# A change to a kernel

A Trainium2 kernel in Tile. Each change is traced through the code before it is run; then its result is given, and at the end why.

## The inputs

From the reference program:

~~~python
D_MODEL = 1024
BATCH = 1
SEQ = 256
DEPTH = 2
HEAD_DIM = 64
DSA_HEADS = 4
DSA_TOPK = 256
IDX_HEADS = 8
IDX_DIM = 32
FOX_HEADS = 6
NSA_HEADS = 6
NSA_KV_GROUPS = 2
NSA_HPG = NSA_HEADS // NSA_KV_GROUPS
NSA_CMP_LEN = 32
NSA_CMP_STRIDE = 16
NSA_SEL_BLOCK = 64
NSA_SEL_N = 16
NSA_WINDOW = 512
NSA_Q_BLOCK = 64
Q_BLOCK = 128
ROPE_THETA = 10000.0
LN_EPS = 1e-5
ALPHA = (2.0 * DEPTH) ** 0.25
BETA = (8.0 * DEPTH) ** -0.25
DSA_W = DSA_HEADS * HEAD_DIM
FOX_W = FOX_HEADS * HEAD_DIM
NSA_W = NSA_HEADS * HEAD_DIM
NSA_KV_W = NSA_KV_GROUPS * HEAD_DIM
MIX_W = DSA_W + FOX_W + NSA_W
IN_WIDTH = sum(w for _, w in IN_SPLITS)
MIX_WIDTH = D_MODEL
CONV_WIDTH = MIX_WIDTH // 2
CONV_GROUPS = 4
CONV_WIN = 31
DN_WIDTH = MIX_WIDTH - CONV_WIDTH
DN_HEADS = 4
DN_HEAD_DIM = DN_WIDTH // DN_HEADS
SHORT_CONV = 4
CHUNK = 64
D_FF_DENSE = 2816
N_EXPERTS = 8
TOP_K = 2
D_FF_EXPERT = 3584
N_DENSE = (DEPTH + 1) // 2
N_MOE = DEPTH // 2
DEEPNORM_ALPHA = (2 * DEPTH) ** 0.25
def setup_inputs(seed=0):
    out = dict(first_inputs(seed))
    for name, value in second_inputs(seed + 1).items():
        if name != "x":
            out[name + "_2"] = value
    return out
def setup_inputs(seed=0):
    import zlib
    import numpy as np
    out = dict(_drawn_inputs(seed))
    spreads = {}
    factors = {'b_ada': 8.0,
     'cmp_pe': 8.0,
     'ln_g': 2.718,
     'ln_b': 2.946,
     'conv_dw_b_2': 5.875,
     'conv_ln_g_2': 5.596,
     'conv_ln_b_2': 7.428,
     'out_norm_g_2': 8.0}
    for name, (base, spread) in spreads.items():
        noise = np.random.default_rng([zlib.crc32(name.encode()), seed]).standard_normal(out[name].shape)
        drawn = base * np.exp(spread * noise) if base else spread * noise
        out[name] = __import__('jax').numpy.asarray(drawn.astype(out[name].dtype))
    for name, factor in factors.items():
        out[name] = (out[name] * factor).astype(out[name].dtype)
    return out
~~~

## The kernel

This version passes the check below. Parts that the changes do not touch are left out, as marked.

~~~python
import math
from contextlib import ExitStack, contextmanager
from itertools import chain, product
import numpy as np
import concourse.bass as bass
import concourse.tile as tile
from concourse import mybir
from concourse._compat import with_exitstack
F32 = mybir.dt.float32
F32R = mybir.dt.float32r
BF = mybir.dt.bfloat16
I32 = mybir.dt.int32
AF = mybir.ActivationFunctionType
ALU = mybir.AluOpType
AX = mybir.AxisListType
PSUM = bass.MemoryType.PSUM
T = 256
D = 1024
KC = 8
UNIT = 2048
ALPHA = 4.0 ** 0.25
LN_EPS = 1e-5
NEG = -1e30
NE = 8
FF = 2816
FFE = 3584
NH = 22
SPLITS = (("dsa_q", 256), ("dsa_k", 64), ("dsa_v", 64), ("idx_q", 256), ("idx_k", 32), ("idx_w", 8),
# ... lines 29 to 31 left out
def _cols():
    at, off = {}, 0
    for name, w in SPLITS:
        at[name] = np.arange(off, off + w)
        off += w
    return at
def _nsa_pairs():
    return np.concatenate([np.concatenate([np.arange(j * 64, j * 64 + 64), np.arange((3 + j) * 64, (3 + j) * 64 + 64)])
                           for j in range(3)])
def _mix_order():
    return np.concatenate([np.arange(256), 640 + _nsa_pairs(), np.arange(256, 640)])
TM = {"R0": ("iq",), "R1": ("dk", "ik", "iw", "ff", "ng", "dv", "pad"), "R2": ("dq",), "R3": ("nq0", "nq1"),
      "R4": ("nq2", "ks"), "R5": ("kw", "vs"), "V0": ("fv0", "fv1"), "V1": ("fv2", "vw")}
WIN_UNITS = (("R1",), ("R0",), ("R2",), ("kc", "vc"), ("g0", "g1"), ("R5",), ("R4",), ("R3",), ("g2", "g3"), ("V1",),
             ("g4", "g5"), ("fk0", "fq0"), ("V0",), ("fk1", "fq1"), ("g6", "g7"), ("fk2", "fq2"))
def _win_cols(n):
    c = _cols()
    if n in TM:
        return np.concatenate([_win_cols(m) for m in TM[n]])
    if n[0] == "g":
        return c["gate"][_mix_order()[int(n[1]) * 128:int(n[1]) * 128 + 128]]
    name = {"iq": "idx_q", "dk": "dsa_k", "ik": "idx_k", "iw": "idx_w", "ff": "fox_f", "ng": "nsa_g", "dv": "dsa_v",
            "dq": "dsa_q", "fv": "fox_v", "fk": "fox_k", "fq": "fox_q", "nq": "nsa_q", "pa": "dsa_v"}.get(n[:2], "nsa_" + n)
    a = c[name]
    if n[:2] == "nq":
        a = a[_nsa_pairs()]
    return a[int(n[2]) * 128:int(n[2]) * 128 + 128] if n[-1].isdigit() else a
DN_FM = ("cv0", "cg0", "cv1", "cg1", "cv2", "cg2", "cv3", "cg3", "k0", "k1", "k2", "k3", "q0", "q1", "q2", "q3",
         "v0", "v1", "v2", "v3")
def _dn_cols(n):
    base = {"cv": 0, "cg": 512, "q": 1024, "k": 1536, "v": 2048, "z": 2560}[n[:-1]]
    return np.arange(base + int(n[-1]) * 128, base + int(n[-1]) * 128 + 128)
LEAD = ("ident", "stri", "iota", "before")
def _consts():
# ... lines 66 to 79 left out
    same = (p[:, None] // 64) == (p[None, :] // 64)
# ... lines 81 to 99 left out
    f["iota"] = np.tile(np.arange(128)[None, :], (128, 1))
# ... lines 101 to 103 left out
    f["before"] = np.tile(lo.reshape(1, 64), (128, 1))
    off, at, parts = 0, {}, []
    for k, v in sorted(f.items(), key=lambda i: i[0] not in LEAD):
        at[k] = (off, v.shape[1])
# ... lines 108 to 110 left out
CONST, CAT = _consts()
NLEAD = sum(CAT[k][1] for k in LEAD)
PC = {}
# ... lines 114 to 120 left out
NPC = _off
def _pack(i):
# ... lines 123 to 126 left out
    rep = lambda v: np.tile(v.reshape(1, -1), (128, 1))
# ... lines 128 to 142 left out
    def fm(w):
        k, n = w.shape
        b = w.reshape(k // 128, 128, n // 128, 128).transpose(1, 2, 0, 3)
        return np.ascontiguousarray(b)
    def tm(w):
        return w.reshape(8, 128, 256).transpose(1, 0, 2).reshape(128, UNIT)
    def km(w):
        return np.ascontiguousarray(w.reshape(-1, 2, 128, 1024).transpose(0, 2, 1, 3)).reshape(-1, 128, UNIT)
    for l in range(2):
        w = a["w_ada"][l]
        ws = w[:, :2048].reshape(8, 128, 4, 2, 256).transpose(3, 0, 2, 1, 4).reshape(8, 8, 128, 256)
        wg = w[:, 2048:].reshape(8, 128, 4, 256).transpose(0, 2, 1, 3).reshape(4, 8, 128, 256)
        w = np.concatenate([ws, wg]).transpose(0, 2, 1, 3)
        out[f"ada{l}"] = np.ascontiguousarray(w).reshape(12, 128, UNIT)
        w = a["w_in"][l]
        us = []
        for u in WIN_UNITS:
            if u[0] in TM:
                us.append(tm(w[:, _win_cols(u[0])]))
            else:
                us.append(fm(w[:, np.concatenate([_win_cols(n) for n in u])]).reshape(128, UNIT))
        out[f"win{l}"] = np.stack(us)
        out[f"wout{l}"] = km(a["w_out"][l][_mix_order()])
        c1 = a["cmp_w1"][l].reshape(2, 2, 16, 64, 64)
        c1 = c1.transpose(1, 3, 0, 2, 4).reshape(128, UNIT)
        out[f"cw1{l}"] = np.ascontiguousarray(c1)
        c2 = a["cmp_w2"][l].transpose(1, 0, 2)
        out[f"cw2{l}"] = np.ascontiguousarray(np.concatenate([c2, c2], 2)).reshape(64, 256)
        w = a["w_in_2"][l]
        us = [tm(w[:, 2560 + 256 * u:2816 + 256 * u]) for u in range(2)]
        us += [fm(w[:, np.concatenate([_dn_cols(DN_FM[2 * u]), _dn_cols(DN_FM[2 * u + 1])])]).reshape(128, UNIT)
               for u in range(10)]
        out[f"din{l}"] = np.stack(us)
# ... lines 176 to 178 left out
    g, u = fm(wg).reshape(128, NH, 1024), fm(wu).reshape(128, NH, 1024)
    out["ffu"] = np.ascontiguousarray(np.stack([g, u], 2).transpose(1, 0, 2, 3)).reshape(NH, 128, UNIT)
    for i in range(2):
        cs = slice(i * 128, i * 128 + 128)
        out["ffu"][i] = tm(np.concatenate([wg[:, cs], wu[:, cs]], 1))
    out["ffd"] = km(a["ffn_w_down_2"][0])
    for n in ("gate", "up"):
        w = a[f"moe_w_{n}_2"][0].reshape(8, 2, 4, 128, 7, 512)
        out["m" + n] = np.ascontiguousarray(w.transpose(0, 4, 1, 3, 2, 5)).reshape(8, 7, 2, 128, UNIT)
    w = a["moe_w_down_2"][0].reshape(8, 7, 2, 2, 128, 1024)
    out["mdown"] = np.ascontiguousarray(w.transpose(0, 1, 2, 4, 3, 5)).reshape(8, 7, 2, 128, UNIT)
    return out
class Net:
    def __init__(self, ctx, tc, d):
        self.tc, self.nc, self.d = tc, tc.nc, d
        nc = self.nc
        pool = lambda n, b, **k: ctx.enter_context(tc.tile_pool(name=n, bufs=b, **k))
# ... lines 196 to 199 left out
        self.px = pool("px", 1)
        self.sm = pool("small", 4)
        self.ps = pool("ps", 1, space=PSUM)
        self.lead = self.cp.tile([128, NLEAD], F32, name="lead")
        self.c = {k: self.lead[:, o:o + w] for k, (o, w) in CAT.items() if k in LEAD}
        self.ident = self.c["ident"]
        self.router = self.cp.tile([128, KC * NE], F32, name="router")
        self.ones = self.cp.tile([128, 128], F32, name="ones")
        self.half = self.cp.tile([128, 1], F32, name="half")
        nc.gpsimd.memset(self.ones, 1.0)
        nc.vector.memset(self.half, -0.5)
    def constants(self, pool):
        nc = self.nc
        self.pre = pool
        self.const = pool.tile([128, CONST.shape[1] - NLEAD], F32, name="const")
        self.pcol = pool.tile([128, NPC], F32, name="pcol")
        self.c.update({k: self.const[:, o - NLEAD:o - NLEAD + w] for k, (o, w) in CAT.items() if k not in LEAD})
        self.pc = {k: self.pcol[:, o:o + w] for k, (o, w) in PC.items()}
        self.identb = pool.tile([128, 128], BF, name="identb")
        self.mask = pool.tile([128, 128], BF, name="mask")
        self.maskc = pool.tile([128, 128], BF, name="maskc")
        self.mean512 = pool.tile([128, 128], F32, name="mean512")
        self.onecol = pool.tile([128, 8, 8], F32, name="onecol")
        self.eps = {}
        for n, v in (("ln", LN_EPS), ("l2", 1e-6)):
            self.eps[n] = pool.tile([128, 1], F32, name="eps_" + n)
# ... lines 226 to 230 left out
    def load_consts(self):
        nc, d = self.nc, self.d
        nc.sync.dma_start(self.const, d["const"][:, NLEAD:])
        nc.sync.dma_start(self.pcol, d["pcol"])
        nc.sync.dma_start(self.router, d["router"])
        nc.vector.tensor_copy(self.identb, self.ident)
        nc.vector.tensor_copy(self.mask, self.c["causal"])
        nc.vector.tensor_copy(self.maskc, self.c["cneg"])
    @contextmanager
    def ahead(self, n):
        tc = self.tc
        p = tc.cur_priority
        tc.cur_priority = max(0, p - n)
        yield
        tc.cur_priority = p + 1
    @contextmanager
    def lane(self, name, base):
        tc = self.tc
        p = tc.cur_priority
        tc.cur_priority = max(self.lanes.get(name, 0), base)
        yield
        self.lanes[name] = tc.cur_priority
        tc.cur_priority = p
    def onehot(self, r):
        return self.ident[:, r:r + 1].to_broadcast([128, 128])
    def psum(self, tag="mm"):
        return self.ps.tile([128, 512], F32, name=tag, tag=tag, bufs={"mm": 4, "s": 2}.get(tag, 1))
    def raw_unit(self, src):
        spare = bool(self.spare)
        r = self.spare.pop(0) if spare else None
        if r is None:
            r = self.raw.tile([128, UNIT], F32, name="raw")
        i = self.nc.sync.dma_start(r, src)
        self.after(i, self.load if spare else None)
        self.load = i
        return r
    def after(self, ins, prev):
        if prev is not None:
            info = mybir.DependencyInfo(mybir.DependencyClass.NoSync, mybir.DependencyReason.DATA)
            self.tc.add_manual_dep(ins.ins, prev.ins.name, info, reason="order")
    def weights(self, src, ahead=3000, hold=None, scale=None, pieces=(0,)):
        nc = self.nc
        with self.ahead(ahead):
# ... lines 274 to 277 left out
            h = self.whi.tile([128, UNIT], F32R, name="whi")
            lo = self.wlo.tile([128, UNIT], F32R, name="wlo")
            for i in pieces:
                v = slice(i * UNIT // len(pieces), (i + 1) * UNIT // len(pieces))
                a = nc.scalar.copy(h[:, v], r[:, v])
                b = nc.vector.tensor_tensor(lo[:, v], r[:, v], h[:, v].bitcast(F32), op=ALU.subtract)
# ... lines 284 to 286 left out
    def fm_chunk(self, out, h, lo, xh, xl, off, kcs, start=True, stop=True):
        nc = self.nc
        n = len(kcs)
        for i, k in enumerate(kcs):
            w = h[:, off + i * 128:off + i * 128 + 128]
            nc.tensor.matmul(out, w, xh[:, k], start=start and i == 0, stop=False)
            nc.tensor.matmul(out, w, xl[:, k], start=False, stop=False)
        for i, k in enumerate(kcs):
            nc.tensor.matmul(out, lo[:, off + i * 128:off + i * 128 + 128], xh[:, k], start=False,
                             stop=stop and i == n - 1)
    def fm_pair(self, src, xh, xl, tag="mm"):
        h, lo = self.weights(src)
        ps = self.psum(tag).rearrange("p (c t) -> p c t", c=2)
        for c in range(2):
            self.fm_chunk(ps[:, c], h, lo, xh, xl, c * 1024, range(KC))
        return ps
    def tm_first(self, srcs, xh, xl):
        w = [self.weights(s, hold=(None, None)) for s in srcs]
        ps = [self.psum().rearrange("p (b n) -> p b n", b=2) for _ in srcs]
        for tb in range(2):
            for (h, lo), p in zip(w, ps):
                self.tm_block(p[:, tb], h, lo, xh, xl, tb, True)
        return ps
    def tm_block(self, out, h, lo, xh, xl, tb, follow=False):
        nc = self.nc
        ts = slice(tb * 128, tb * 128 + 128)
        n = 0
        for a, b in ((xh, h), (xh, lo), (xl, h)) if follow else ((xh, h), (xl, h), (xh, lo)):
            for k in range(KC):
                nc.tensor.matmul(out, a[:, k, ts], b[:, k * 256:k * 256 + 256], start=n == 0, stop=n == 3 * KC - 1)
                n += 1
    def tm_unit(self, src, xh, xl, tag="mm"):
        h, lo = self.weights(src)
        ps = self.psum(tag).rearrange("p (b n) -> p b n", b=2)
        for tb in range(2):
            self.tm_block(ps[:, tb], h, lo, xh, xl, tb)
        return ps
    def onto(self, ps, w, yh, yl, j, tb, c, last):
        nc = self.nc
        ts = slice(tb * 128, tb * 128 + 128)
        h, lo = w
        mm = lambda a, b, end=False: nc.tensor.matmul(ps, a, b, start=False, stop=end, skip_group_check=True)
        for i in range(2):
            k, cs = 2 * j + i, slice(i * 1024 + c * 512, i * 1024 + c * 512 + 512)
            mm(yh[:, k, ts], h[:, cs])
            mm(yh[:, k, ts], lo[:, cs])
            mm(yl[:, k, ts], h[:, cs], last and i == 1)
# ... lines 334 to 341 left out
        def add(js):
            for j in js:
                w = self.weights(srcs[j], scale=scale)
                for tb in range(2):
                    for c in range(2):
                        self.onto(ps[tb][c], w, yh, yl, j, tb, c, False)
        def end(js, then):
            w = [self.weights(srcs[j], scale=scale) for j in js]
            for tb in range(2):
                for c in range(2):
                    for j, wj in zip(js, w):
                        self.onto(ps[tb][c], wj, yh, yl, j, tb, c, j == js[-1])
                then(tb, ps[tb])
        return add, end
    def parts(self):
        return (self.xp.tile([128, KC, T], F32R, name="xhi", tag="xhi"),
                self.xp.tile([128, KC, T], F32R, name="xlo", tag="xlo"))
    def split(self, xh, xl, v):
        a = self.nc.scalar.copy(xh, v)
        self.nc.vector.tensor_tensor(xl, v, xh.bitcast(F32), op=ALU.subtract)
        return a
    def rstd(self, out, var):
        return self.nc.gpsimd.tensor_tensor(out, var, self.half[:, 0:1].to_broadcast([128, var.shape[1]]), op=ALU.pow)
    def stats(self, parts, eps):
        nc = self.nc
        st = self.sm.tile([128, 2, 6], F32, name="bst")
        for c in range(2):
            nc.vector.bn_stats(st[:, c], parts[c])
        mv = self.sm.tile([128, 2], F32, name="mv")
        nc.vector.bn_aggr(mv, st)
        nc.vector.tensor_scalar(mv[:, 1:2], mv[:, 1:2], eps, None, op0=ALU.add)
        self.pow = self.rstd(mv[:, 1:2], mv[:, 1:2])
        return mv
    def norm(self, g, b, mod=None, into=None, whole=False):
        nc = self.nc
        x = self.px.tile([128, KC, T], F32, name="x", tag="x")
        xh, xl = (None, None) if whole else into or self.parts()
        def block(tb, ps):
            ts = slice(tb * 128, tb * 128 + 128)
            with self.ahead(6000):
                mv = self.stats(ps, LN_EPS / ALPHA ** 2)
                tr = []
                for c in range(2):
                    n = self.xp.tile([128, 512], F32, name="n", tag="sq", bufs=2)
# ... lines 386 to 390 left out
                def out(to, c, g, b, on_act):
                    for k in range(4):
                        q = 4 * c + k
                        o = to[:, q, ts] if to.shape[1] == KC else to[:, k]
                        gq, bq = g[:, q:q + 1], b[:, q:q + 1]
                        if on_act:
                            r = nc.scalar.activation(o, tr[c][:, k], AF.Identity, scale=gq, bias=bq)
                        else:
                            r = nc.vector.tensor_scalar(o, tr[c][:, k], gq, bq, op0=ALU.mult, op1=ALU.add)
                    return r
# ... lines 401 to 406 left out
                for c in range(2):
                    cs = slice(4 * c, 4 * c + 4)
                    if mod:
                        u = self.xp.tile([128, 4, 128], F32, name="u", tag="sq", bufs=2)
# ... lines 411 to 420 left out
    def ada(self, l):
        nc = self.nc
        cols = self.pre.tile([128, 16], F32, name=f"ada{l}")
        self.adac[l] = cols
        for first, n0, n in ((True, 0, 2), (False, 8, 1)):
# ... lines 426 to 437 left out
            if not first:
                self.grow[l] = row = self.pre.tile([128, 256], F32, name=f"grow{l}")
                b = self.xp.tile([128, 256], F32, name="bgate", tag="sq", bufs=2)
# ... lines 441 to 444 left out
            row = self.xp.tile([128, 512], F32, name="adarow", tag="sq", bufs=2)
# ... lines 446 to 453 left out
        if l:
            m = self.pre.tile([128, 16], F32, name="mod")
# ... lines 456 to 461 left out
    def rope(self, out, ps, hd, rep=1):
# ... lines 463 to 467 left out
        t = self.hw.tile([128, 2, 256], F32, name="t", tag="tmp", bufs=3)[:, :, :n]
        a = out if rep == 1 else self.hw.tile([128, 2, 256], F32, name="t", tag="tmp", bufs=3)[:, :, :n]
# ... lines 470 to 480 left out
    def turn(self, x, chunks=2):
        o = self.psum("s").rearrange("p (c t) -> p c t", c=2)
        for c in range(chunks):
            for tb in range(2):
                self.nc.tensor.transpose(o[:, c, tb * 128:tb * 128 + 128], x[:, tb, c * 128:c * 128 + 128], self.ident)
        return o
    def attend(self, o, q, kp, vs, bias=None, first=True, last=True, cum=None, gate=None):
        nc = self.nc
        pt = self.hw.tile([128, 2, 384], F32, name="pt", tag="pt")
        for tb in range(2):
            K = 128 * (tb + 1)
# ... lines 492 to 501 left out
            st = self.sm.tile([128, 6], F32, name="st")
            nc.vector.tensor_reduce(st[:, 0:2], s, axis=AX.X, op=ALU.max, negate=True)
            p = self.hw.tile([128, 2, K], F32, name="p", tag=f"p{tb}", bufs=2)
# ... lines 505 to 522 left out
    def hybrid(self, l, x, xh, xl):
        with ExitStack() as es:
            self.hw = es.enter_context(self.tc.tile_pool(name=f"hw{l}", bufs=1))
            return self._hybrid(l, x, xh, xl)
    def zero_tiles(self):
        hw = self.hw
        zero = lambda t: self.after(self.nc.gpsimd.memset(t, 0.0), self.hold[2])
        self.kp = {}
        self.ikp = hw.tile([128, 4, T], F32, name="ikp", tag="ikp")
        self.cumt = hw.tile([128, T], F32, name="cumt")
        zero(self.ikp)
        zero(self.cumt)
        for n in ("dk", "ks", "kw", "fk0", "fk2"):
            self.kp[n] = t = hw.tile([128, 2, T], F32, name="kp_" + n)
# ... lines 537 to 539 left out
    def _hybrid(self, l, x, uh, ul):
        nc, d, hw = self.nc, self.d, self.hw
        self.zero_tiles()
        sg = self.xp.tile([128, KC, T], F32, name="sg", tag="z")
        vs, vw = (hw.tile([128, 2, 128], F32, name=n) for n in ("vs", "vw"))
        vf = hw.tile([128, 2, 384], F32, name="vf")
        r1 = hw.tile([128, 2, 96], F32, name="r1")
        q = {}
        def qtile(n):
            q[n] = hw.tile([128, T], F32, name="q_" + n, tag="q", bufs=7)
            return q[n]
        cw2 = hw.tile([64, 2, 128], F32, name="cw2")
        nc.gpsimd.dma_start(cw2, d[f"cw2{l}"].rearrange("p (s o) -> p s o", s=2))
        mh = hw.tile([128, KC, T], F32R, name="mh")
        ml = hw.tile([128, KC, T], F32R, name="ml")
        def mixed(o, c):
            m = hw.tile([128, T], F32, name="m", tag="m")
            nc.vector.scalar_tensor_tensor(m, o, 0.5, sg[:, c], op0=ALU.mult, op1=ALU.mult)
            nc.scalar.copy(mh[:, c], m)
            nc.vector.tensor_tensor(ml[:, c], m, mh[:, c].bitcast(F32), op=ALU.subtract)
        vcol = lambda v, o: (lambda kb: v[:, kb, o:o + 64])
        def key(n, src):
            nc.scalar.activation(self.kp[n][0:64, 0], src[0:64], AF.Copy, scale=0.125)
            nc.scalar.activation(self.kp[n][64:128, 1], src[64:128], AF.Copy, scale=0.125)
        def dsa(c):
            o = self.psum("o")[:, :T]
            self.attend(o, q[f"dq{c}"], self.kp["dk"], [vcol(r1, 32)] * 2, self.dsab)
            mixed(o, c)
        def fox(c):
            o = self.psum("o")[:, :T]
            self.attend(o, q[f"fq{c}"], self.kp[f"fk{c}"], [vcol(vf, 128 * c + 64 * a) for a in range(2)], cum=2 * c)
            mixed(o, 5 + c)
        def nsa(j):
            o = self.psum("o")[:, :T]
            nc.tensor.matmul(o, self.vcb[0:30], self.pct[0:30, j], start=True, stop=False, skip_group_check=True)
            gate = lambda b: self.gates[:, :, 6 * b + j:6 * b + j + 4:3]
            self.attend(o, q[f"rq{j}"], self.kp["ks"], [vcol(vs, 64 * a) for a in range(2)], first=False, last=False,
                        gate=gate(1))
            self.attend(o, q[f"rq{j}"], self.kp["kw"], [vcol(vw, 64 * a) for a in range(2)], first=False, gate=gate(2))
            mixed(o, 2 + j)
        def rotated(n=256):
            return hw.tile([128, 2, 256], F32, name="rot", tag="rot", bufs=2)[:, :, :n]
        def raw_queries(ps, names):
            t = rotated(128 * len(names))
            nc.scalar.copy(t, ps[:, :, :128 * len(names)])
            o = self.turn(t, len(names))
            for c, n in enumerate(names):
                nc.scalar.copy(qtile(n), o[:, c])
        first = self.tm_first([d[f"win{l}"][u] for u in range(2)], uh, ul)
        for ui, names in enumerate(WIN_UNITS):
# ... lines 590 to 600 left out
            if n[0] == "g":
                c = int(n[1])
                th = hw.tile([128, 2, 256], F32, name="th", tag="tmp", bufs=3)
# ... lines 604 to 659 left out
            elif n == "V1":
# ... lines 661 to 664 left out
                G = hw.tile([128, D], F32, name="G", tag="ikp")
# ... lines 666 to 684 left out
    def small_tm(self, l, v):
        nc, hw = self.nc, self.hw
        self.iw = hw.tile([128, 2, 8], F32, name="iw")
        nc.vector.tensor_scalar(self.iw, v[:, :, 0:8], 8.0 ** -0.5, None, op0=ALU.mult)
        self.gates = hw.tile([128, 2, 18], F32, name="gates")
        nc.scalar.activation(self.gates, v[:, :, 14:32], AF.Tanh, scale=0.5)
        nc.vector.tensor_scalar(self.gates, self.gates, 0.5, 0.5, op0=ALU.mult, op1=ALU.add)
        f = hw.tile([128, 2, 6], F32, name="f")
        nc.vector.tensor_tensor(f, v[:, :, 8:14], self.pc["b_f", l][:, None].to_broadcast([128, 2, 6]), op=ALU.add)
        e = hw.tile([128, 2, 6], F32, name="fe")
# ... lines 695 to 704 left out
    def index(self, iq0, iq1):
        nc, hw = self.nc, self.hw
        self.dsab = []
        acc = []
        for tb in range(2):
            K = 128 * (tb + 1)
            a = hw.tile([128, K], F32, name=f"isc{tb}")
            for c, iq in enumerate((iq0, iq1)):
                for g in range(tb + 1):
# ... lines 714 to 716 left out
                    r = hw.tile([128, 512], F32, name="relu", tag="tmp", bufs=3)
# ... lines 718 to 728 left out
        with self.lane("topk", self.tc.cur_priority + 600):
            for r in range(8):
                for tb in range(2):
                    m8 = self.sm.tile([128, 8], F32, name="m8")
                    nc.vector.max(m8, acc[tb])
                    nc.vector.match_replace(acc[tb], m8, acc[tb], -3e38)
            for tb in range(2):
                K = 128 * (tb + 1)
                b = hw.tile([128, K], BF, name=f"dsab{tb}")
# ... lines 738 to 742 left out
    def compress(self, l, kc, vc, cw1, cw2):
        nc, hw = self.nc, self.hw
        cmp = hw.tile([128, 2, 2, T], F32, name="cmp", tag="ikp")
        for s, src in enumerate((kc, vc)):
# ... lines 747 to 759 left out
            h = hw.tile([64, 30], F32, name=f"ch{s}")
# ... lines 761 to 763 left out
            if s == 0:
                nc.tensor.matmul(ps2[:, 0:30], cw2[:, 0], h, start=True, stop=True)
                self.kcb = hw.tile([128, 30], F32, name="kcb")
                nc.vector.scalar_tensor_tensor(self.kcb, ps2[:, 0:30], 0.0625, self.c["bdk"], op0=ALU.mult, op1=ALU.mult)
            else:
                nc.tensor.matmul(ps2[0:30, 0:128], h, cw2[:, 1], start=True, stop=True)
                self.vcb = hw.tile([32, 128], F32, name="vcb")
                nc.vector.scalar_tensor_tensor(self.vcb[0:30], ps2[0:30, 0:128], 0.5, self.c["bdv"][0:30], op0=ALU.mult,
                                               op1=ALU.mult)
    def cmp_scores(self, nq):
        nc, hw = self.nc, self.hw
# ... lines 775 to 778 left out
        e = hw.tile([128, 2, 6, 15], F32, name="ce")
        m = hw.tile([128, 2, 6], F32, name="cm")
# ... lines 781 to 796 left out
        self.pct = hw.tile([32, 3, T], F32, name="pct")
# ... lines 798 to 804 left out
    def mixer(self, l, x, xh, xl, whole=False):
        with ExitStack() as es:
            self.hw = es.enter_context(self.tc.tile_pool(name=f"dw{l}", bufs=1))
            return self._mixer(l, x, xh, xl, whole)
    def _mixer(self, l, x, xh, xl, whole):
        nc, d, hw, pc, tc = self.nc, self.d, self.hw, self.pc, self.tc
        base = tc.cur_priority
        src = d[f"din{l}"]
        cpad = hw.tile([128, 4, 30 + T], F32, name="cpad")
        nc.gpsimd.memset(cpad[:, :, 0:30], 0.0)
        dba = hw.tile([128, KC * 8], F32, name="dba")
        nc.gpsimd.dma_start(dba, d[f"dba{l}"])
        bah, bal = (hw.tile([128, KC * 8], F32R, name=n) for n in ("bah", "bal"))
        self.split(bah, bal, dba)
        zg = hw.tile([128, 2, 512], F32, name="zg")
# ... lines 820 to 824 left out
        for c in range(4):
            ps = self.fm_pair(src[2 + c], xh, xl)
            th = hw.tile([128, T], F32, name="th", tag="c1", bufs=4)
# ... lines 828 to 831 left out
        cacc = hw.tile([128, 4, T], F32, name="cacc")
# ... lines 833 to 840 left out
        qk = hw.tile([128, 4, 2, T], F32, name="qk")
        vf = hw.tile([128, 4, T], F32, name="vf", tag="vf")
        ssp = self.psum("t")
        def short(n, ps):
            h = int(n[1])
            pad = hw.tile([128, 4 + T], F32, name="pad", tag="pad", bufs=3)
# ... lines 847 to 849 left out
            acc = hw.tile([128, T], F32, name="sacc", tag="c1", bufs=4)
# ... lines 851 to 858 left out
            sq = hw.tile([128, T], F32, name="sq1", tag="c1", bufs=4)
            nc.scalar.activation(sq, t, AF.Square)
            i = (0 if n[0] == "k" else 4) + h
            nc.tensor.matmul(ssp[0:8, 0:T], self.onecol[:, i], sq, start=i == 0, stop=i == 7, skip_group_check=True)
        for u in range(6, 12):
            ps = self.fm_pair(src[u], xh, xl)
            for c in range(2):
                short(DN_FM[2 * u - 4 + c], ps[:, c])
            if u == 8:
# ... lines 868 to 872 left out
                ba8 = hw.tile([8, T], F32, name="ba8")
                nc.scalar.copy(ba8, pb[0:8, 0:T])
                pb = self.psum("o")
                ba = hw.tile([128, 2, 8], F32, name="ba")
# ... lines 877 to 880 left out
        def joined():
            add, end = self.project(d[f"dout{l}"], yh, yl, x)
            with self.lane("fill", base + 20000):
                self.conv_norm(l, cacc, yh, yl)
                add((0, 1))
            return end
# ... lines 887 to 890 left out
    def conv_norm(self, l, a, yh, yl):
        nc, hw, pc = self.nc, self.hw, self.pc
# ... lines 893 to 897 left out
        for c in range(0, 4, 2):
            sq = self.xp.tile([128, 2, T], F32, name="sq", tag="sq", bufs=2)
            nc.scalar.activation(sq, a[:, c:c + 2], AF.Square)
            for j in range(2):
                nc.tensor.matmul(var[:, :T], self.mean512, sq[:, j], start=c + j == 0, stop=c + j == 3)
        rs = hw.tile([128, T], F32, name="crs", tag="c1", bufs=4)
        nc.scalar.activation(rs, var[:, :T], AF.Ln, bias=self.eps["ln"])
# ... lines 905 to 910 left out
    def softplus_neg(self, out, tmp, x, sign):
        nc = self.nc
        nc.scalar.activation(tmp, x, AF.Abs)
        nc.scalar.activation(tmp, tmp, AF.Exp, scale=-1.0)
        nc.scalar.activation(tmp, tmp, AF.Ln, bias=1.0)
        nc.vector.tensor_scalar(out, x, sign, 0.0, op0=ALU.mult, op1=ALU.min)
        nc.vector.tensor_tensor(out, out, tmp, op=ALU.subtract)
    def delta(self, l, ba, ssp, qk, vf, zg, yh, yl, joined):
        nc, hw, pc = self.nc, self.hw, self.pc
        self.tc.keep_in_program_order(nc.scalar.preload_act_table_set("natural_log_exp_and_others"))
        t4 = lambda n: hw.tile([128, 2, 4], F32, name=n)
        lb, tmp, g, sp = t4("lb"), t4("tmp4"), t4("g4"), t4("sp4")
        self.softplus_neg(lb, tmp, ba[:, :, 0:4], 1.0)
        at = t4("at")
        nc.vector.tensor_tensor(at, ba[:, :, 4:8], pc["dt", l][:, None].to_broadcast([128, 2, 4]), op=ALU.add)
        self.softplus_neg(sp, tmp, at, -1.0)
        al = hw.tile([128, 4], F32, name="al")
        nc.scalar.activation(al, pc["a_log", l], AF.Exp)
        nc.vector.tensor_tensor(g, sp, al[:, None].to_broadcast([128, 2, 4]), op=ALU.mult)
        ss8 = hw.tile([8, T], F32, name="ss8")
# ... lines 931 to 938 left out
        G = t4("G")
        nc.vector.tensor_copy(G, p[:, 0:8].rearrange("p (b h) -> p b h", b=2))
        glc = hw.tile([128, 4, 4], F32, name="glc")
        nc.vector.tensor_copy(glc, p[:, 8:24].rearrange("p (n h) -> p n h", n=4))
        egl = hw.tile([128, 4, 4], F32, name="egl")
        nc.scalar.activation(egl, glc, AF.Exp)
        gl = t4("gl")
        for c in range(2):
            r = slice(64 * c, 64 * c + 64)
            nc.vector.tensor_copy(gl[r], glc[r, c:4:2])
        lr = hw.tile([128, 2, 8], F32, name="lr")
        nc.vector.tensor_scalar(lr, p[:, 32:48].rearrange("p (b n) -> p b n", b=2), -0.5, None, op0=ALU.mult)
        lk, lq = lr[:, :, 0:4], lr[:, :, 4:8]
        fr = hw.tile([128, 2, 12], F32, name="fr")
# ... lines 953 to 960 left out
        nc.vector.tensor_scalar(kbg, kbg, -1.0, None, op0=ALU.mult)
        nc.vector.tensor_tensor(kde, cb, gl, op=ALU.add)
        nc.scalar.activation(kde, kde, AF.Exp)
        nc.scalar.activation(beta, lb, AF.Exp)
        frt = hw.tile([128, T], F32, name="frt")
# ... lines 966 to 970 left out
        kbd = self.xp.tile([128, 2, 2, 4, 128], F32, name="kbd", tag="z")
        kb, kd = kbd[:, 0], kbd[:, 1]
        vb = hw.tile([128, 2, 4, 128], F32, name="vb")
# ... lines 974 to 984 left out
        LT = hw.tile([128, 2, 4, 128], F32, name="LT", tag="LT")
        AT = hw.tile([128, 2, 4, 128], F32, name="AT", tag="vf")
        for h in range(4):
# ... lines 988 to 992 left out
            E = hw.tile([128, 2, 2, 128], F32, name="E", tag="E", bufs=2)
# ... lines 994 to 1006 left out
        X, XT = {}, {}
        for tb in range(2):
            CT = hw.tile([128, 4, 128], F32, name="CT", tag="CT", bufs=2)
            nc.vector.tensor_tensor(CT, LT[:, tb], bc(lv[:, 0]), op=ALU.mult)
            XT[tb] = hw.tile([128, 4, 128], F32, name="XT", tag=f"XT{tb}", bufs=2)
# ... lines 1012 to 1015 left out
            X[tb] = hw.tile([128, 4, 128], F32, name="X", tag=f"X{tb}", bufs=2)
            nc.scalar.copy(X[tb].rearrange("p h c -> p (h c)"), p)
        for v in range(1, 6):
            for tb in range(2):
                CT = hw.tile([128, 4, 128], F32, name="CT", tag="CT", bufs=2)
# ... lines 1021 to 1024 left out
                Y = hw.tile([128, 4, 128], F32, name="Y", tag="Y", bufs=2)
# ... lines 1026 to 1029 left out
                if v < 5:
# ... lines 1031 to 1033 left out
                    Xn = hw.tile([128, 4, 128], F32, name="X", tag=f"X{tb}", bufs=2)
                    nc.vector.tensor_tensor(Xn, X[tb], pw.rearrange("p (h c) -> p h c", h=4), op=ALU.subtract)
                    X[tb] = Xn
                XTn = hw.tile([128, 4, 128], F32, name="XT", tag=f"XT{tb}", bufs=2)
                nc.vector.tensor_tensor(XTn, XT[tb], pz.rearrange("p (h c) -> p h c", h=4), op=ALU.subtract)
                XT[tb] = XTn
        wT = hw.tile([128, 2, 4, 128], F32, name="wT", tag="LT")
# ... lines 1041 to 1046 left out
        S = None
        for n in range(4):
# ... lines 1049 to 1056 left out
            if n % 2 == 0:
                vn = hw.tile([128, 4, 128], F32, name="vn", tag="X0", bufs=2)
# ... lines 1059 to 1070 left out
            if n < 3:
                Sn = hw.tile([128, 4, 128], F32, name="S", tag="X1", bufs=2)
# ... lines 1073 to 1078 left out
                S = Sn
            if n % 2 == 0:
                continue
            ms = self.sm.tile([128, 4], F32, name="ms")
            sq = hw.tile([128, 4, 128], F32, name="osq", tag="Y", bufs=2)
            pov = po.rearrange("p (h c) -> p h c", h=4)
            for h in range(4):
                nc.scalar.activation(sq[:, h], pov[:, h], AF.Square, accum_out=ms[:, h:h + 1])
            nc.vector.tensor_scalar(ms, ms, ALPHA ** 2 / 128, ALPHA ** 2 * 1e-6, op0=ALU.mult, op1=ALU.add)
            self.rstd(ms, ms)
            og = hw.tile([128, 4, 128], F32, name="og", tag="CT", bufs=2)
# ... lines 1090 to 1100 left out
    def ffn(self, x, xh, xl):
        with ExitStack() as es:
            self.hw = es.enter_context(self.tc.tile_pool(name="ff", bufs=1))
            nc, d, hw = self.nc, self.d, self.hw
            hh = hw.tile([128, NH, T], F32R, name="hh")
            hl = hw.tile([128, NH, T], F32R, name="hl")
            def act(g, u):
                s = hw.tile([128, 2, 128], F32, name="s", tag="s", bufs=2)
                nc.scalar.activation(s, g, AF.Silu)
                h = hw.tile([128, 2, 128], F32, name="h", tag="h", bufs=2)
                nc.vector.scalar_tensor_tensor(h, s, 1.0 / ALPHA, u, op0=ALU.mult, op1=ALU.mult)
                return h
            for i, ps in enumerate(self.tm_first([d["ffu"][i] for i in range(2)], xh, xl)):
                h = act(ps[:, :, 0:128], ps[:, :, 128:256])
                p = self.psum("t")[:, :T]
                for tb in range(2):
                    nc.tensor.transpose(p[:, tb * 128:tb * 128 + 128], h[:, tb], self.ident)
                self.split(hh[:, i], hl[:, i], p)
            for i in range(2, NH):
                ps = self.fm_pair(d["ffu"][i], xh, xl).rearrange("p c (b t) -> p c b t", b=2)
                h = act(ps[:, 0], ps[:, 1])
                self.split(hh[:, i], hl[:, i], h.rearrange("p b t -> p (b t)"))
            block, st = self.norm(self.pc["lnf_g", 0], self.pc["lnf_b", 0])
            add, end = self.project(d["ffd"], hh, hl, x)
            add(range(10))
            end((10,), block)
            return st
    def moe(self, x, out):
        with ExitStack() as es:
            self.hw = es.enter_context(self.tc.tile_pool(name="moe", bufs=1))
            self._moe(x, out)
    def _moe(self, x, out):
        nc, d, hw, tc = self.nc, self.d, self.hw, self.tc
        room = ((hw, "oht", 1), (hw, "my", 1), (hw, "gh", 2), (hw, "gl", 2), (self.xp, "xlo", 1))
        self.spare = [None] * 4 + [p.tile([128, UNIT], F32, name="spare", tag=t, bufs=b) for p, t, b in room]
        y = self.xp.tile([128, 2, D], F32, name="y", tag="xhi")
        xh = self.xp.tile([128, 2, D], F32R, name="xth", tag="z")
        xl = hw.tile([128, 2, D], F32R, name="xtl")
        lg, sel, slot = (hw.tile([128, 2, 8], F32, name=n) for n in ("lg", "sel", "slot"))
        oh = hw.tile([128, 2, NE, 128], F32R, name="oh", tag="oh")
        rt = self.router.rearrange("p (k e) -> p k e", k=KC)
        bf = self.c["before"].rearrange("p (a b) -> p a b", a=8)
        at = self.psum("t")
        hold = self.hold
        for tb in range(2):
            ts = slice(tb * 128, tb * 128 + 128)
            with self.ahead(5000):
                p = self.psum("o")
                for k in range(KC):
                    nc.tensor.matmul(p[:, 0:8], x[:, k, ts], rt[:, k], start=k == 0, stop=k == KC - 1)
                nc.vector.tensor_copy(lg[:, tb], p[:, 0:8])
                le = lg[:, tb, :, None].to_broadcast([128, 8, 8])
                lo = lg[:, tb, None].to_broadcast([128, 8, 8])
                m, m2 = (self.sm.tile([128, 8, 8], F32, name=n, bufs=1) for n in ("cmpm", "cmpm2"))
                nc.vector.tensor_tensor(m2, lo, le, op=ALU.is_equal)
                nc.vector.tensor_tensor(m2, m2, bf, op=ALU.mult)
                nc.vector.tensor_tensor(m, lo, le, op=ALU.is_gt)
                nc.vector.tensor_tensor(m, m, m2, op=ALU.add)
                nc.vector.tensor_reduce(sel[:, tb], m, axis=AX.X, op=ALU.add)
                nc.vector.tensor_scalar(sel[:, tb], sel[:, tb], 1.5, None, op0=ALU.is_lt)
                o = at[:, 8 * tb:8 * tb + 8]
                if tb:
                    nc.tensor.matmul(o, self.ones, sel[:, 0], start=True, stop=False)
                nc.tensor.matmul(o, self.c["stri"], sel[:, tb], start=tb == 0, stop=True)
                nc.vector.tensor_scalar(slot[:, tb], sel[:, tb], -1e4, 1e4, op0=ALU.mult, op1=ALU.add)
                nc.vector.tensor_tensor(slot[:, tb], slot[:, tb], o, op=ALU.add)
                for e in range(2):
                    b = nc.vector.tensor_scalar(oh[:, tb, e], self.c["iota"], slot[:, tb, e:e + 1], None, op0=ALU.is_equal)
                for c in range(2):
                    p = self.psum()
                    for k in range(4):
                        nc.tensor.transpose(p[:, k * 128:k * 128 + 128], x[:, 4 * c + k, ts], self.ident)
                    cs = slice(c * 512, c * 512 + 512)
                    self.split(xh[:, tb, cs], xl[:, tb, cs], p)
                    nc.scalar.copy(y[:, tb, cs], p)
        def places(oh, slot, es):
            for e in es:
                for tb in range(2):
                    nc.vector.tensor_scalar(oh[:, tb, e], self.c["iota"], slot[:, tb, e:e + 1], None, op0=ALU.is_equal)
        def back(oh, dt):
            ohf = oh.bitcast(F32) if dt is F32R else oh
            oht = hw.tile([128, NE, T], dt, name="oht", tag="oht")
            for e in range(0, NE, 2):
                p = self.psum("o")
                for i in range(2):
                    for tb in range(2):
                        nc.tensor.transpose(p[:, i * 256 + tb * 128:i * 256 + tb * 128 + 128], ohf[:, tb, e + i], self.ident)
                nc.scalar.copy(oht[:, e:e + 2], p.rearrange("p (e t) -> p e t", e=2))
            return oht
        def gather(e, tag="o", low=nc.vector.tensor_copy):
            gh = hw.tile([128, KC, 256], F32R, name="gh", tag="gh", bufs=2)
            gl = hw.tile([128, KC, 256], F32R, name="gl", tag="gl", bufs=2)
            for k in range(0, KC, 2):
                for src, dst, ev in ((xh, gh, nc.scalar.copy), (xl, gl, low)):
                    p = self.psum(tag)
                    for i in range(2):
# ... lines 1197 to 1200 left out
            self.hold = a, self.hold[1], None
            return gh, gl
        early = [(None, hold[1]), (None, b), (None, b)]
        with self.ahead(5000):
            G = {0: gather(0, "mm", nc.scalar.copy)}
        nc.tensor.matmul(at[:, 16:24], self.ones, sel[:, 0], start=True, stop=False)
        nc.tensor.matmul(at[:, 16:24], self.ones, sel[:, 1], start=False, stop=True)
        mc = hw.tile([128, 1], F32, name="mc")
        nc.vector.tensor_reduce(mc, at[:, 16:24], axis=AX.X, op=ALU.max)
        mci = hw.tile([128, 1], I32, name="mci")
        nc.vector.tensor_copy(mci, mc)
        self.spare += [self.px.tile([128, UNIT], F32, name="spare", tag="x")] + [None] * 8
        mx = hw.tile([128, 2], F32, name="mx")
        nc.vector.tensor_reduce(mx, lg, axis=AX.X, op=ALU.max)
        comb = hw.tile([128, 2, 8], F32, name="comb")
# ... lines 1216 to 1223 left out
        H, YD, PP = {}, {}, {}
        def proj(e, b, n):
            gh, gl = G[e // 2]
            es = slice((e % 2) * 128, (e % 2) * 128 + 128)
            p = self.psum()
            for hf in range(2):
                h, lo = self.weights(d[n][e, b, hf], hold=early.pop(0), pieces=range(4)) if early else self.weights(d[n][e, b, hf])
                for i in range(4):
                    k, cs = hf * 4 + i, slice(i * 512, i * 512 + 512)
                    nc.tensor.matmul(p, gh[:, k, es], h[:, cs], start=k == 0, stop=False)
                    nc.tensor.matmul(p, gl[:, k, es], h[:, cs], start=False, stop=False)
                for i in range(4):
                    k, cs = hf * 4 + i, slice(i * 512, i * 512 + 512)
                    nc.tensor.matmul(p, gh[:, k, es], lo[:, cs], start=False, stop=k == KC - 1)
            PP[e, b, n] = p
        def act(e, b):
            sg = self.xp.tile([128, 512], F32, name="msg", tag="sq", bufs=2)
            nc.scalar.activation(sg, PP.pop((e, b, "mgate")), AF.Silu)
            nc.vector.tensor_tensor(sg, sg, PP.pop((e, b, "mup")), op=ALU.mult)
            H[e, b] = sg
        def turn(e, b):
            sg = H.pop((e, b))
            pt = self.psum("t")
            for i in range(4):
                nc.tensor.transpose(pt[:, i * 128:i * 128 + 128], sg[:, i * 128:i * 128 + 128], self.ident)
            hh = hw.tile([128, 512], F32R, name="mhh", bufs=2)
            hl = hw.tile([128, 512], F32R, name="mhl", bufs=2)
            nc.scalar.copy(hh, pt)
            nc.vector.tensor_tensor(hl, pt, hh.bitcast(F32), op=ALU.subtract)
            H[e, b] = hh, hl
        def down(e, b):
# ... lines 1255 to 1266 left out
                        if part == 0:
                            nc.tensor.matmul(yd[c], hh[:, fs], h[:, ws], start=b == 0 and f == 0, stop=False)
                            nc.tensor.matmul(yd[c], hl[:, fs], h[:, ws], start=False, stop=False)
                        else:
                            nc.tensor.matmul(yd[c], hh[:, fs], lo[:, ws], start=False, stop=b == 6 and f == 3)
            if b < 6:
                return
            my = hw.tile([128, 2, 2, 512], F32R, name="my", tag="my")
            for c in range(2):
                yh, yl = my[:, c, 0], my[:, c, 1]
                self.split(yh, yl, yd[c])
                H[e, "y", c] = yh, yl
        def scatter(e, tags="oooo"):
            for c in range(2):
                yh, yl = H.pop((e, "y", c))
                for tb in range(2):
                    p = self.psum(tags[2 * c + tb])
                    o = oht[:, e, tb * 128:tb * 128 + 128]
                    nc.tensor.matmul(p, o, yh, start=True, stop=False)
                    nc.tensor.matmul(p, o, yl, start=False, stop=True)
                    cs = slice(c * 512, c * 512 + 512)
                    nc.vector.scalar_tensor_tensor(y[:, tb, cs], p, comb[:, tb, e:e + 1], y[:, tb, cs], op0=ALU.mult,
                                                   op1=ALU.add)
        blocks = [(e, b) for e in range(NE) for b in range(7)]
        for n, (e, b) in enumerate(blocks):
            if n == 2:
                oht = back(oh, F32R)
            proj(e, b, "mgate")
            if n:
                turn(*blocks[n - 1])
            proj(e, b, "mup")
            act(e, b)
            if n:
                down(*blocks[n - 1])
            if b == 1 and e:
                scatter(e - 1)
            if b == 3 and e % 2 and e + 1 < NE:
                G[e // 2 + 1] = gather(e + 1)
            if n == len(blocks) - 4:
                gb = self.rows()
        with self.ahead(4000):
            turn(*blocks[-1])
        down(*blocks[-1])
        scatter(NE - 1, ("t", "o", "s", "s"))
        with tc.issue_after(self.load.ins):
            most = nc.values_load(mci[0:1, 0:1], min_val=0, max_val=T)
        with tc.If(most > 128):
            slot2 = hw.tile([128, 2, 8], F32, name="slot2")
            nc.vector.tensor_scalar(slot2, slot, -128.0, None, op0=ALU.add)
            oh = hw.tile([128, 2, NE, 128], F32, name="oh", tag="oh")
            places(oh, slot2, range(NE))
            self.overflow(oh, back(oh, F32), comb, xh, xl, y)
        self.final(y, gb, out)
    def rows(self):
        nc = self.nc
        r = self.px.tile([1, 2, D], F32, name="rows", tag="x")
        nc.sync.dma_start(r, self.d["rows"][None])
        gb = self.xp.tile([128, 2, D], F32, name="gb", tag="xlo")
        for i, c in product(range(2), range(2)):
            p = self.psum("o")
            nc.tensor.matmul(p, self.ones[0:1], r[:, i, c * 512:c * 512 + 512], start=True, stop=True)
            nc.scalar.copy(gb[:, i, c * 512:c * 512 + 512], p)
        return gb
    def overflow(self, oh, oht, comb, xh, xl, y):
        nc, d, hw = self.nc, self.d, self.hw
        for e in range(NE):
            xe = hw.tile([128, KC, 128], F32, name="xe", tag="gh", bufs=2)
# ... lines 1334 to 1342 left out
            for b in range(7):
                pp = []
                for n in ("mgate", "mup"):
                    p = self.psum()
                    for hf in range(2):
                        w = self.raw.tile([128, UNIT], F32, name="raw")
# ... lines 1349 to 1353 left out
                sg = self.xp.tile([128, 512], F32, name="msg", tag="sq", bufs=2)
# ... lines 1355 to 1359 left out
                hT = self.xp.tile([128, 512], F32, name="ohT", tag="sq", bufs=2)
                nc.scalar.copy(hT, pt)
                for hf in range(2):
                    w = self.raw.tile([128, UNIT], F32, name="raw")
# ... lines 1364 to 1370 left out
            for c in range(2):
                ye = self.xp.tile([128, 512], F32, name="oye", tag="sq", bufs=2)
                nc.scalar.copy(ye, yd[c])
                for tb in range(2):
                    p = self.psum()
                    nc.tensor.matmul(p, oht[:, e, tb * 128:tb * 128 + 128], ye, start=True, stop=True)
                    cs = slice(c * 512, c * 512 + 512)
                    nc.vector.scalar_tensor_tensor(y[:, tb, cs], p, comb[:, tb, e:e + 1], y[:, tb, cs], op0=ALU.mult,
                                                   op1=ALU.add)
    def final(self, y, gb, out):
        nc, d, hw = self.nc, self.d, self.hw
        for tb in range(2):
            mv = self.stats([y[:, tb, c * 512:c * 512 + 512] for c in range(2)], LN_EPS / ALPHA ** 2)
            for c in range(2):
                cs = slice(c * 512, c * 512 + 512)
                o = hw.tile([128, 512], F32, name="fo", tag=("gh", "gl")[c], bufs=2)
                nc.vector.scalar_tensor_tensor(o, y[:, tb, cs], mv[:, 0:1], gb[:, 0, cs], op0=ALU.subtract, op1=ALU.mult)
                nc.vector.scalar_tensor_tensor(o, o, mv[:, 1:2], gb[:, 1, cs], op0=ALU.mult, op1=ALU.add)
                nc.sync.dma_start(out[tb * 128:tb * 128 + 128, cs], o)
def net(tc, d, out, stop=6, x0=0):
    with ExitStack() as ctx:
        n = Net(ctx, tc, d)
        nc = tc.nc
        n.adac, n.grow, n.mod, n.steps, n.hold, n.lanes, n.spare, n.load = {}, {}, None, None, (None,) * 3, {}, [], None
        x = n.px.tile([128, KC, T], F32, name="x", tag="x")
        n.xp = ctx.enter_context(tc.tile_pool(name="xp", bufs=1))
        with tc.tile_pool(name="pre", bufs=1) as pre:
            n.constants(pre)
            if x0 < 2:
                n.crep = pre.tile([128, KC, 32], F32, name="crep")
# ... lines 1401 to 1415 left out
            for k in range(0, KC, 2):
                v = x[:, k:k + 2]
                if x0 < 2:
                    a = n.adac[x0]
                    v = n.xp.tile([128, 2, T], F32, name="u", tag="sq", bufs=2)
# ... lines 1421 to 1434 left out
def kernel(**inputs):
    import concourse.bacc as _bacc
    from concourse.bass_utils import run_bass_kernel_spmd as _run
    arrays = _pack(inputs)
    nc = _bacc.Bacc("TRN2", target_bir_lowering=False, num_devices=1)
    d = {n: nc.dram_tensor(f"in_{n}_dram", a.shape, F32, kind="ExternalInput").ap() for n, a in arrays.items()}
    out = nc.dram_tensor("out_0_dram", (T, D), F32, kind="ExternalOutput").ap()
    with tile.TileContext(nc) as tc:
        net(tc, d, out)
    r = _run(nc, [{f"in_{n}_dram": a for n, a in arrays.items()}], core_ids=[0])
    return r.results[0]["out_0_dram"].reshape(1, T, D)
~~~

## The check

Each version is built for the chip and then run in the instruction-level simulator with its race detector on. The run must end, and the outputs must be finite and agree with the reference within bounds. A version can fail by a data race, a semaphore race, a deadlock, NaN or inf, wrong values, a read of memory that it has not written, or a refusal by the build. The simulator fills memory that was never written with NaN and refuses most reads of bytes that still belong to an earlier tile. Tile gives a tile its slot at its first write; tiles of one tag take their slots in the order in which the code first writes them, while other ready work may be reordered; a deadlock over slots is found when the kernel is built. The race detector takes semaphore waits and drains, with what follows from them, as order. Queue order serves between TensorE's matmuls and transposes, except in the row-tile case below; on another engine it does not order a compute instruction's write after an earlier compute instruction's read, whatever the distance. It also counts as data races, when nothing orders them, two engines on one PSUM bank and 32-partition quadrant, reads included; two matmuls from different row tiles of one tiling mode into one bank and quadrant; and two Pool instructions in which different Q7 cores both read or both write the same 16 partitions, the cores being counted from each operand's start partition. A wait on an engine's compute instruction covers its earlier compute instructions. Most reads of SBUF or PSUM bytes last written under another tensor's name are refused, padding included.

## Change 1, to the kernel above

~~~diff
--- before.py
+++ after.py
@@ -1131,8 +1131,10 @@
             self._moe(x, out)
     def _moe(self, x, out):
         nc, d, hw, tc = self.nc, self.d, self.hw, self.tc
-        room = ((hw, "oht", 1), (hw, "my", 1), (hw, "gh", 2), (hw, "gl", 2), (self.xp, "xlo", 1))
-        self.spare = [None] * 4 + [p.tile([128, UNIT], F32, name="spare", tag=t, bufs=b) for p, t, b in room]
+        room = [p.tile([128, UNIT], F32, name="spare", tag=t, bufs=b) for p, t, b in
+                ((hw, "room0", 1), (hw, "oht", 1), (hw, "room1", 1), (hw, "my", 1), (hw, "gh", 2), (hw, "gl", 2),
+                 (self.xp, "xlo", 1))]
+        self.spare = [None] * 4 + room[2:] + room[:2]
         y = self.xp.tile([128, 2, D], F32, name="y", tag="xhi")
         xh = self.xp.tile([128, 2, D], F32R, name="xth", tag="z")
         xl = hw.tile([128, 2, D], F32R, name="xtl")
@@ -1151,7 +1153,7 @@
                 nc.vector.tensor_copy(lg[:, tb], p[:, 0:8])
                 le = lg[:, tb, :, None].to_broadcast([128, 8, 8])
                 lo = lg[:, tb, None].to_broadcast([128, 8, 8])
-                m, m2 = (self.sm.tile([128, 8, 8], F32, name=n, bufs=1) for n in ("cmpm", "cmpm2"))
+                m, m2 = (self.xp.tile([128, 8, 8], F32, name="m", tag="sq", bufs=2) for _ in range(2))
                 nc.vector.tensor_tensor(m2, lo, le, op=ALU.is_equal)
                 nc.vector.tensor_tensor(m2, m2, bf, op=ALU.mult)
                 nc.vector.tensor_tensor(m, lo, le, op=ALU.is_gt)
~~~

### Trace

1. Hunks, in order.
   - Hunk 1 builds `room` as seven [128, 2048] F32 tiles of 8 KiB per partition: new tags `room0` and `room1`, then `oht`, `my`, `gh`, `gl`, `xlo`. The list becomes `[None] * 4 + room[2:] + room[:2]`.
   - Hunk 2 moves `m` and `m2` of the router from the `small` pool to tag `sq` of `xp`, with two slots.

2. List order. The indices are room[0]=room0, room[1]=oht, room[2]=room1, room[3]=my, room[4]=gh, room[5]=gl, room[6]=xlo. The new queue is None×4, room1, my, gh, gl, xlo, room0, oht. Before, it was None×4, oht, my, gh, gl, xlo. Later `self.spare += [... tag="x"] + [None] * 8` only appends. So the `oht` spare moves from position 4 to position 10, counting from 0.

3. Which weight unit pops which entry? `raw_unit` does `self.spare.pop(0)`, and the DMA `dma_start(r, src)` is that tile's first write. `proj` calls `self.weights` once per `hf`, so it takes two units. The body of `weights` is partly left out; its printed part uses one raw `r` per call. The body of `down` is also partly left out; `mdown` has two 2048-wide units per block, and four `f` slices of 1024 columns fill exactly two.
   - n=0: mgate takes units 0 and 1, mup takes 2 and 3, all None.
   - n=1: mgate takes room1 and my; mup takes gh and gl; `down(0,0)` takes xlo and room0.
   - n=2: the next unit, number 10, is the `oht` spare, taken by `proj(0, 2, "mgate")`.

4. Does anything write tag `oht` before that? At n=2 the loop first runs `if n == 2:` / `oht = back(oh, F32R)`, and only then `proj(e, b, "mgate")`. `back` allocates `hw.tile([128, NE, T], dt, name="oht", tag="oht")` and writes it with `nc.scalar.copy(oht[:, e:e + 2], ...)`. In the old order the spare was written at n=1, ahead of this. Now the real `oht` is written first and the spare second, in a tag with `bufs=1`. If `down` took fewer than two units, the spare would come later still, so that unseen count does not rescue the order.

5. When does the real `oht` release its slot? Its readers are `o = oht[:, e, ...]` in `scatter`, for e = 0 through 7, and `self.overflow(oh, back(oh, F32), ...)` builds a separate tile. The last reader is therefore `scatter(NE - 1, ...)` after the loop, and the spare's DMA must wait for it.

6. Can that scatter finish without the spare's weights? The spare holds the first half of `mgate` for block (0, 2). Its values feed `nc.tensor.matmul(p, gh[:, k, es], h[:, cs], ...)`, then `act(0,2)`, `turn` and `down(0,2)`. The sums run from `start=b == 0 and f == 0` to `stop=b == 6 and f == 3`, so `yd` for expert 0 needs block 2. `self.split(yh, yl, yd[c])` follows at b=6, and `scatter(0)` reads that result. So `scatter(0)`, a reader of `oht`, needs the DMA, which needs the slot that `scatter(0)` keeps. This is a cycle of true data dependences closed by the wait for the slot. The `ahead` priority in `weights` cannot break it, because tiles of one tag are first written in code order.

7. Do the other moved spares have the same fault? `my` is written as unit 5 in n=1; the real `my` comes at `down(0,6)`. `gh` and `gl` have two slots: gather(0) takes one, the spare the other, and gather(2) waits on tiles consumed in n=1. `xlo` is written in n=1, before `rows` writes `gb` under that tag. room0 and room1 have no other tenant. These close on those positions.

8. Does `sq` with two slots stall in the router? `m2` is written first by `is_equal`, then `m` by `is_gt`; both are free after `tensor_reduce(sel[:, tb], m, ...)`. No other `sq` tile is written between them in code order. Each is 256 bytes wide in a slot already 2 KiB wide. All operands are SBUF F32 on VectorE, and both tiles are fully written before being read. This closes.

9. Space: the two new tags add 16 KiB per partition in the `moe` pool. The total cannot be formed, since the `raw`, `whi` and `wlo` buffer counts lie in lines left out of `__init__`.

10. Weighing. The `oht` cycle exists on every schedule and is met while the build allocates slots; the space growth remains only an unformed sum. The forecast is a deadlock over the single `oht` slot, between unit 10's load and the scatters.

Verdict before the run: it deadlocks (chance of passing: 4 in 100).

### Result

The version deadlocked.

~~~text
DeadlockException: Deadlock detected!
Tile spare_9744 (needed by I-10155, InstDMACopy from kernel.py::263) is waiting for a slot of tag 'oht' of pool 'moe' (bufs=1); all of that tag's slots are held by oht_10129.
If the tiles on a line above must be live at the same time, raise bufs= for their tag or give some of them another tag.
  line 1444, in kernel: with tile.TileContext(nc) as tc:
~~~

## Trying a fix

Steps 2 to 6 found this fault: `spare_9744` is the `oht` spare taken as unit 10, `I-10155` its load at `kernel.py::263`, and `oht_10129` the real tile from `back`, holding the only slot of tag `oht` of pool `moe`. The spare must again be loaded before `back` writes.

~~~diff
--- before.py
+++ after.py
@@ -1135,5 +1135,5 @@
                 ((hw, "room0", 1), (hw, "oht", 1), (hw, "room1", 1), (hw, "my", 1), (hw, "gh", 2), (hw, "gl", 2),
                  (self.xp, "xlo", 1))]
-        self.spare = [None] * 4 + room[2:] + room[:2]
+        self.spare = [None] * 4 + room[1:] + room[:1]
         y = self.xp.tile([128, 2, D], F32, name="y", tag="xhi")
         xh = self.xp.tile([128, 2, D], F32R, name="xth", tag="z")
~~~

The queue becomes four None, then `oht`, `room1`, `my`, `gh`, `gl`, `xlo`, `room0`. The `oht` spare is unit 4 in block (0, 1), ahead of `back` and read without it, while unit 10 gets `room0`, which has no other tenant. `my` and `xlo` still precede their later tenants. The 16 KiB of new tags stays; its total rests on left-out buffer counts and is the main remaining risk. Chance of passing: 87 in 100.

The patched version passed the check.

The run confirms that the new order ends the deadlock, that the two new tiles, 8 KiB per partition each, fit, and that outputs agree; it was not run on a chip. The patch cures the fault: `back` again waits only for readers of the `oht` spare that come before it, as it did before the change. Both halves of the change stay, though no run tested either alone. That `room0` is unit 10 rests on two units for the partly left-out `down`; `oht` as unit 4 does not. Any place in the queue whose load and readers all come before `back` would also break this cycle, though no other place was run.

## Why change 1 failed

Tiles of one tag are first written in the order in which the code writes them, so with one slot the first tenant's readers must be able to finish without the second tenant. The rule comes from the stated check. Before the change the `oht` spare followed the four `None` entries directly. Its load and its readers, all in block (0, 1), came ahead of `back` and needed nothing from it.

On a chip. The build stops while the instructions are being ordered, so no program exists and nothing reaches a chip.

The trace in hindsight. Steps 4 to 6 decided it: `back` stands before `proj` at n=2, and `scatter(0)`, a reader of `oht`, depends on the blocked load. Recounting the queue gives the same eleventh entry. Step 3 rested on the partly left-out `weights` and `down`, with two units for `down` inferred from the shapes; the message fits that count. Step 9 left the space total open; the patched version passed with both new tiles, so space is settled. The `sq` move of step 8 also stands in the patched version.

To carry over. When a list of borrowed one-slot buffers is reordered, count at which unit each entry is popped and compare that with the first write of the tag's other tenant, then, if that tenant is written first, ask whether any of its readers depends on the late load.
